# Hybrid layer: stick-breaking attention, pooling, spatial gating, then squared-ReLU feed-forward

A Trainium2 kernel in Tile, and a series of changes to it. Each change is traced through the code, then its result is given.

The kernel runs one layer over 512 tokens of width 1024. Weight chunks are loaded by DMA into `raw` tiles and split by ScalarE and VectorE into a high and a low `F32R` part (`whi`, `wlo`); `mm3` then forms each weight product from three matmuls into PSUM. Python generators chained in `work` give TensorE projection and gating steps between the stages of `attention`, which uses sigmoids, a reversed product scan and transposes. Most activations live in shared rings of 2 KiB slots (`main`, `out`, `tmp`, `nb`, `be`, `a`), and the eight PSUM banks are divided among the tags `mm`, `z`, `tr` and `av`. Tile orders every read and write through its dependencies and hands a slot on only after all accesses to its earlier tile are done.

## The reference

~~~python
import jax, jax.numpy as jnp
from jax import lax
import numpy as np
D_MODEL = 1024
BATCH = 1
SEQ = 512
DEPTH = 1
SB_HEADS = 8
SB_HEAD_DIM = 64
SB_WIDTH = SB_HEADS * SB_HEAD_DIM
SB_BLOCK = 128
POOL_WINDOWS = (2, 4, 8, 16)
POOL_GROUPS = 4
POOL_GROUP_DIM = 64
POOL_WIDTH = POOL_GROUPS * POOL_GROUP_DIM
GM_GROUPS = 4
GM_GROUP_DIM = 64
GM_WIDTH = GM_GROUPS * GM_GROUP_DIM
GM_CHUNK = 128
N_BRANCH = 3
D_FF = 4 * D_MODEL
RMS_EPS = 1e-6
IN_SIZES = (SB_WIDTH, SB_WIDTH, SB_WIDTH, POOL_WIDTH, GM_WIDTH, GM_WIDTH, N_BRANCH * D_MODEL)
D_IN = sum(IN_SIZES)
IN_SPLITS = tuple(int(s) for s in np.cumsum(IN_SIZES)[:-1])
kernel_name = "hybrid_stickbreak_pool_gmlp_block"
def rms_norm(x, gain):
    xf = x.astype(jnp.float32)
    y = xf * lax.rsqrt(jnp.mean(xf * xf, axis=-1, keepdims=True) + RMS_EPS)
    return (y * gain.astype(jnp.float32)).astype(x.dtype)
def stick_breaking_attention(q, k, v):
    B, S, H, Dh = q.shape
    scale = Dh ** -0.5
    outs = []
    for blk in range(S // SB_BLOCK):
        q0 = blk * SB_BLOCK
        q1 = q0 + SB_BLOCK
        qb = q[:, q0:q1]
        kb = k[:, :q1]
        vb = v[:, :q1]
        z = jnp.einsum('bthd,bshd->bhts', qb, kb).astype(jnp.float32) * scale
        t_idx = q0 + jnp.arange(SB_BLOCK)[:, None]
        s_idx = jnp.arange(q1)[None, :]
        strict = s_idx < t_idx
        log_not = jnp.where(strict, jax.nn.log_sigmoid(-z), 0.0)
        suffix = lax.cumsum(log_not, axis=3, reverse=True) - log_not
        a = jnp.where(strict, jnp.exp(jax.nn.log_sigmoid(z) + suffix), 0.0).astype(v.dtype)
        outs.append(jnp.einsum('bhts,bshd->bthd', a, vb))
    return jnp.concatenate(outs, axis=1)
def multiscale_pool(p, w_pool, pool_scale):
    B, S, _ = p.shape
    pg = p.reshape(B, S, POOL_GROUPS, POOL_GROUP_DIM)
    csum = jnp.cumsum(pg.astype(jnp.float32), axis=1)
    pos = jnp.arange(S, dtype=jnp.float32)
    pooled = []
    for g, w in enumerate(POOL_WINDOWS):
        cg = csum[:, :, g]
        shifted = jnp.pad(cg, ((0, 0), (w, 0), (0, 0)))[:, :S]
        count = jnp.minimum(pos + 1.0, float(w))[None, :, None]
        pooled.append((cg - shifted) / count - pg[:, :, g].astype(jnp.float32))
    pooled = jnp.stack(pooled, axis=2).astype(p.dtype)
    mixed = jnp.einsum('bsgc,gcd->bsgd', pooled, w_pool)
    return mixed.reshape(B, S, POOL_WIDTH) * pool_scale
def chunked_spatial_gating(u, v, gm_gain, w_spatial, b_spatial):
    B, S, _ = u.shape
    u = jax.nn.gelu(u)
    v = rms_norm(jax.nn.gelu(v), gm_gain)
    n_chunks = S // GM_CHUNK
    vc = v.reshape(B, n_chunks, GM_CHUNK, GM_GROUPS, GM_GROUP_DIM)
    causal = jnp.tril(jnp.ones((GM_CHUNK, GM_CHUNK), dtype=bool))
    ws = jnp.where(causal[None], w_spatial, 0.0).astype(v.dtype)
    mixed = jnp.einsum('gtp,bnpgc->bntgc', ws, vc) + b_spatial.T[:, :, None]
    return u * mixed.reshape(B, S, GM_WIDTH)
def setup_inputs(seed: int = 0) -> dict:
    key = jax.random.key(seed)
    ks = jax.random.split(key, 18)
    def nrm(k, shape, scale):
        return jax.random.normal(k, shape, jnp.float32) * scale
    def gain(k, shape):
        return 1.0 + 0.05 * jax.random.normal(k, shape, jnp.float32)
    return {
        "x": nrm(ks[0], (BATCH, SEQ, D_MODEL), 1.0),
        "w_in": nrm(ks[1], (DEPTH, D_MODEL, D_IN), D_MODEL ** -0.5),
        "w_pool": nrm(ks[2], (DEPTH, POOL_GROUPS, POOL_GROUP_DIM, POOL_GROUP_DIM), POOL_GROUP_DIM ** -0.5),
        "pool_scale": gain(ks[3], (DEPTH, POOL_WIDTH)),
        "gm_gain": gain(ks[4], (DEPTH, GM_WIDTH)),
        "w_spatial": nrm(ks[5], (DEPTH, GM_GROUPS, GM_CHUNK, GM_CHUNK), GM_CHUNK ** -0.5),
        "b_spatial": gain(ks[6], (DEPTH, GM_GROUPS, GM_CHUNK)),
        "w_br_sb": nrm(ks[7], (DEPTH, SB_WIDTH, D_MODEL), SB_WIDTH ** -0.5),
        "w_br_pool": nrm(ks[8], (DEPTH, POOL_WIDTH, D_MODEL), POOL_WIDTH ** -0.5),
        "w_br_gm": nrm(ks[9], (DEPTH, GM_WIDTH, D_MODEL), GM_WIDTH ** -0.5),
        "w_out": nrm(ks[10], (DEPTH, D_MODEL, D_MODEL), D_MODEL ** -0.5),
        "g_mix_pre": gain(ks[11], (DEPTH, D_MODEL)),
        "g_mix_post": gain(ks[12], (DEPTH, D_MODEL)),
        "g_ff_pre": gain(ks[13], (DEPTH, D_MODEL)),
        "g_ff_post": gain(ks[14], (DEPTH, D_MODEL)),
        "w_ff_in": nrm(ks[15], (DEPTH, D_MODEL, D_FF), D_MODEL ** -0.5),
        "w_ff_out": nrm(ks[16], (DEPTH, D_FF, D_MODEL), D_FF ** -0.5),
    }
def reference(x, w_in, w_pool, pool_scale, gm_gain, w_spatial, b_spatial, w_br_sb, w_br_pool,
              w_br_gm, w_out, g_mix_pre, g_mix_post, g_ff_pre, g_ff_post, w_ff_in, w_ff_out):
    B, S, D = x.shape
    for l in range(DEPTH):
        h = rms_norm(x, g_mix_pre[l])
        proj = h @ w_in[l]
        q, k, v, p_in, gm_u, gm_v, gate_in = jnp.split(proj, IN_SPLITS, axis=-1)
        o_sb = stick_breaking_attention(q.reshape(B, S, SB_HEADS, SB_HEAD_DIM),
                                        k.reshape(B, S, SB_HEADS, SB_HEAD_DIM),
                                        v.reshape(B, S, SB_HEADS, SB_HEAD_DIM)).reshape(B, S, SB_WIDTH)
        o_pool = multiscale_pool(p_in, w_pool[l], pool_scale[l])
        o_gm = chunked_spatial_gating(gm_u, gm_v, gm_gain[l], w_spatial[l], b_spatial[l])
        gates = jax.nn.sigmoid(gate_in.reshape(B, S, N_BRANCH, D))
        merged = (gates[:, :, 0] * (o_sb @ w_br_sb[l])
                  + gates[:, :, 1] * (o_pool @ w_br_pool[l])
                  + gates[:, :, 2] * (o_gm @ w_br_gm[l]))
        x = x + rms_norm(merged @ w_out[l], g_mix_post[l])
        h = rms_norm(x, g_ff_pre[l])
        ff = jnp.square(jax.nn.relu(h @ w_ff_in[l])) @ w_ff_out[l]
        x = x + rms_norm(ff, g_ff_post[l])
    return x
_drawn_inputs = setup_inputs
def setup_inputs(seed=0):
    import zlib
    import numpy as np
    out = dict(_drawn_inputs(seed))
    spreads = {}
    factors = {'gm_gain': 4.758, 'b_spatial': 3.078}
    for name, (base, spread) in spreads.items():
        noise = np.random.default_rng([zlib.crc32(name.encode()), seed]).standard_normal(out[name].shape)
        drawn = base * np.exp(spread * noise) if base else spread * noise
        out[name] = __import__('jax').numpy.asarray(drawn.astype(out[name].dtype))
    for name, factor in factors.items():
        out[name] = (out[name] * factor).astype(out[name].dtype)
    return out
~~~

## The kernel

This version passes the check below.

~~~python
from contextlib import ExitStack
from itertools import chain
import concourse.bass as bass
import concourse.tile as tile
from concourse import mybir
from concourse._compat import with_exitstack
from concourse.masks import make_identity
F32 = mybir.dt.float32
F32R = mybir.dt.float32r
BF16 = mybir.dt.bfloat16
I32 = mybir.dt.int32
AF = mybir.ActivationFunctionType
ALU = mybir.AluOpType
PSUM = bass.MemoryType.PSUM
P = 128
T = 512
D = 1024
NT = T // P
KD = D // P
HEADS = 8
DH = 64
FF = 4096
EPS = 1e-6
GELU_C = 0.044715
GELU_S = 1.5957691216057308
C_Q, C_K, C_V, C_P, C_U, C_GV, C_G = 0, 512, 1024, 1536, 1792, 2048, 2304
CHUNK = 1024
AHEAD = 3
RAW, HL = 3, 6
FILLS = (2, 1, 2, 6)
WARM = 13
V_ORDER = [("x", 0), ("w",), (0, 0), ("x", 1), ("w",), (0, 1), (1, 0), (1, 1), ("w",), (0, 2), (1, 2),
           ("x", 2), (2, 0), (2, 1), (2, 2), ("w",), (0, 3), (1, 3), (2, 3), ("x", 3), (3, 0), (3, 1),
           (3, 2), (3, 3)]
@with_exitstack
def trunk_layer(ctx: ExitStack, tc: tile.TileContext, x, w_in, w_pool, pool_scale, gm_gain,
                w_spatial, b_spatial, w_br_sb, w_br_pool, w_br_gm, w_out, g_mix_pre,
                g_mix_post, g_ff_pre, g_ff_post, w_ff_in, w_ff_out, out):
    nc = tc.nc
    x2 = x[0]
    o2 = out[0]
    cst = ctx.enter_context(tc.tile_pool(name="cst", bufs=1))
    wp = ctx.enter_context(tc.tile_pool(name="wp", bufs=1))
    sb = ctx.enter_context(tc.tile_pool(name="sb", bufs=1))
    sm = ctx.enter_context(tc.tile_pool(name="sm", bufs=4))
    RINGS = {"main": 18, "out": 16, "tmp": 12, "nb": 2, "be": 2, "a": 4}
    def slot(ring, name, dt=F32):
        return sb.tile([P, T], dt, name=name, tag=ring, bufs=RINGS[ring])
    w_in_k = w_in[0].rearrange("(k p) n -> p k n", p=P)
    w_out_k = w_out[0].rearrange("(k p) n -> p k n", p=P)
    ff_in_k = w_ff_in[0].rearrange("(k p) n -> p k n", p=P)
    ff_out_k = w_ff_out[0].rearrange("(k p) n -> p k n", p=P)
    br_sb_k = w_br_sb[0].rearrange("(k p) n -> p k n", p=P)
    br_pool_k = w_br_pool[0].rearrange("(k p) n -> p k n", p=P)
    br_gm_k = w_br_gm[0].rearrange("(k p) n -> p k n", p=P)
    plan = []
    def plan_cols(w, c0, n=256):
        first = len(plan)
        for k in range(0, w.shape[1], CHUNK // n):
            plan.append([w[:, k:k + CHUNK // n, c0:c0 + n]])
        return range(first, len(plan))
    use = {}
    use["v"] = plan_cols(w_in_k, C_V, 512)
    def plan_qk(hp):
        first = len(plan)
        for w0 in (C_Q, C_K):
            plan.append([w_in_k[:, :, w0 + hp * P:w0 + hp * P + P]])
        return range(first, len(plan))
    use["qk0"] = plan_qk(0)
    use["qk1"] = plan_qk(1)
    use["u"] = plan_cols(w_in_k, C_U)
    use["qk2"] = plan_qk(2)
    use["gv"] = plan_cols(w_in_k, C_GV)
    use["qk3"] = plan_qk(3)
    use["p"] = plan_cols(w_in_k, C_P)
    PARTS = 2
    def plan_part(dd):
        for b in (1, 2):
            use["g", b, dd] = plan_cols(w_in_k, C_G + b * D + dd * 256)
        use["br", dd] = range(len(plan), len(plan) + 1)
        plan.append([br_pool_k[:, :, dd * 256:dd * 256 + 256],
                     br_gm_k[:, :, dd * 256:dd * 256 + 256]])
    for dd in range(PARTS):
        plan_part(dd)
    for dd in range(KD // 2):
        if dd >= PARTS:
            plan_part(dd)
        use["g", 0, dd] = plan_cols(w_in_k, C_G + dd * 256)
        use["sb", dd] = range(len(plan), len(plan) + 1)
        plan.append([br_sb_k[:, :, dd * 256:dd * 256 + 256]])
    for hf in range(2):
        use["wo", hf] = plan_cols(w_out_k, hf * 512, 512)
    NB = 4
    FT = FF // P // NB
    for b in range(NB):
        for f in range(0, FT, 2):
            use["f1", b, f] = plan_cols(ff_in_k, (b * FT + f) * P)
        for hf in range(2):
            use["f2", b, hf] = plan_cols(ff_out_k[:, b * FT:(b + 1) * FT, :], hf * 512, 512)
    loaded, made = [], []
    def load_chunk():
        raw = wp.tile([P, CHUNK], F32, name="raw", bufs=RAW)
        at = 0
        for v in plan[len(loaded)]:
            _, a, b = v.shape
            nc.sync.dma_start(raw[:, at:at + a * b].rearrange("p (a b) -> p a b", a=a), v)
            at += a * b
        loaded.append(raw)
    def split_chunk():
        if len(loaded) == len(made):
            load_chunk()
        raw = loaded[len(made)]
        hi = wp.tile([P, CHUNK], F32R, name="whi", bufs=HL)
        lo = wp.tile([P, CHUNK], F32R, name="wlo", bufs=HL)
        nc.scalar.copy(hi, raw)
        nc.vector.tensor_sub(lo, raw, hi.bitcast(F32))
        at = 0
        outs = []
        for v in plan[len(made)]:
            _, a, b = v.shape
            outs.append(tuple(t[:, at:at + a * b].rearrange("p (a b) -> p a b", a=a)
                              for t in (hi, lo)))
            at += a * b
        made.append(outs)
    def weights(key):
        r = use[key]
        while len(made) < min(len(plan), r.stop + AHEAD):
            split_chunk()
        return [made[i] for i in r]
    def by_k(chunks):
        return [(h[:, k, :], l[:, k, :]) for (h, l), in chunks for k in range(h.shape[1])]
    def split(src, hi, lo, scale=None):
        if scale is None:
            nc.scalar.copy(hi, src)
            nc.vector.tensor_sub(lo, src, hi.bitcast(F32))
        else:
            nc.scalar.activation(hi, src, AF.Copy, scale=scale)
            nc.vector.scalar_tensor_tensor(lo, src, scale, hi.bitcast(F32), ALU.mult,
                                           ALU.subtract)
    def mm3(ps, left, right, first, last):
        (lh, ll), (rh, rl) = left, right
        nc.tensor.matmul(ps, lhsT=lh, rhs=rh, start=first, stop=False)
        nc.tensor.matmul(ps, lhsT=lh, rhs=rl, start=False, stop=False)
        nc.tensor.matmul(ps, lhsT=ll, rhs=rh, start=False, stop=last)
    def cut(pair, s):
        return pair[0][:, s], pair[1][:, s]
    def rstd(ssq, n, name):
        v = sm.tile([P, 1], F32, name=name + "v")
        nc.vector.tensor_scalar(v, ssq, 1.0 / n, EPS, ALU.mult, ALU.add)
        r = sm.tile([P, 1], F32, name=name + "r")
        nc.gpsimd.tensor_tensor(r, v, mhalf, ALU.pow)
        return r
    def rstd2(two, name):
        s = sm.tile([P, 1], F32, name=name + "s")
        nc.vector.tensor_add(s, two[:, 0:1], two[:, 1:2])
        return rstd(s, D, name)
    def square_sum(src, acc):
        nc.scalar.activation(slot("tmp", "junk"), src, AF.Square, accum_out=acc)
    def norm(xt, gain):
        two = sm.tile([P, 2], F32, name="n2")
        for g in range(2):
            square_sum(xt[g], two[:, g:g + 1])
        r = rstd2(two, "n")
        hn = []
        for g in range(2):
            hn.append(slot("tmp", "hn"))
            nc.vector.scalar_tensor_tensor(hn[g], xt[g], r, gain[g], ALU.mult, ALU.mult)
        return hn
    def transpose_to(hn, hT, t, banks):
        for g in range(2):
            pt = banks(g).rearrange("p (j t) -> p j t", j=4)
            for j in range(4):
                nc.tensor.transpose(pt[:, j, :], hn[g][:, j * P:(j + 1) * P], ident)
            ks, ts_ = slice(4 * g, 4 * g + 4), slice(t * P, (t + 1) * P)
            split(pt, hT[0][:, ks, ts_], hT[1][:, ks, ts_])
    def load_x(t, ring):
        xt = [slot(ring, "xt") for _ in range(2)]
        for g in range(2):
            nc.sync.dma_start(xt[g], x2[t * P:(t + 1) * P, g * T:(g + 1) * T])
        return xt
    def bcast_row(src, tiles):
        for g, t in enumerate(tiles):
            n = t.shape[1]
            nc.sync.dma_start(
                t, src[g * n:(g + 1) * n].rearrange("(o n) -> o n", o=1).broadcast_to([P, n]))
        return tiles
    psum = ctx.enter_context(tc.tile_pool(name="psum", bufs=1, space=PSUM))
    def bank(tag, name, dt=F32):
        return psum.tile([P, T], dt, name=name, tag=tag,
                         bufs={"mm": 3, "z": 2, "tr": 2, "av": 1}[tag])
    xts = [None] * NT
    xts[0] = load_x(0, "out")
    gpre = bcast_row(g_mix_pre[0], [slot("nb", "gpre") for _ in range(2)])
    load_chunk()
    xts[1] = load_x(1, "out")
    load_chunk()
    load_chunk()
    xts[2] = load_x(2, "out")
    load_chunk()
    xts[3] = load_x(3, "out")
    warm = slot("a", "warm").bitcast(BF16)[:, :T]
    nc.vector.memset(warm, 0.0)
    wps = bank("av", "warm")
    for _ in range(WARM):
        nc.tensor.matmul(wps, lhsT=warm[:, :P], rhs=warm, start=True, stop=True)
    ident = cst.tile([P, P], F32, name="ident")
    make_identity(nc, ident)
    mhalf = cst.tile([P, 1], F32, name="mhalf")
    nc.gpsimd.memset(mhalf, -0.5)
    zeros = cst.tile([P, 1], F32, name="zeros")
    nc.gpsimd.memset(zeros, 0.0)
    def act_pair():
        return tuple(sb.tile([P, KD, T], F32R, name=f"hT{n}", tag=f"hT{n}", bufs=1)
                     for n in range(2))
    if True:
        hT = act_pair()
        def h_at(k, ts_=slice(0, T)):
            return hT[0][:, k, ts_], hT[1][:, k, ts_]
        vT = [None] * NT
        psv = [None] * NT
        def v_part(t, c):
            if c == 0:
                psv[t] = bank("mm", "psv")
            wk = by_k([made[c]])
            for j, w in enumerate(wk):
                k = c * len(wk) + j
                mm3(psv[t], h_at(k, slice(t * P, (t + 1) * P)), w, k == 0, k == KD - 1)
            if c == len(use["v"]) - 1:
                vT[t] = [slot("main", "v", F32R).rearrange("p (h a d) -> p h a d", h=4, a=2)
                         for _ in range(2)]
                for g in range(2):
                    split(psv[t][:, g * 256:(g + 1) * 256].rearrange("p (h d) -> p h d", h=4),
                          vT[t][g][:, :, 0, :], vT[t][g][:, :, 1, :])
        def norm_tile(t):
            transpose_to(norm(xts[t], gpre), hT, t, lambda g: bank("z", "trx"))
        for step in V_ORDER:
            if step[0] == "x":
                norm_tile(step[1])
            elif step[0] == "w":
                split_chunk()
            else:
                v_part(*step)
        def proj(wk, c):
            ps = bank("mm", "psc")
            for k in range(KD):
                mm3(ps, cut(wk[k], slice(c, c + P)), h_at(k), k == 0, k == KD - 1)
                yield
            return ps
        oT = [None] * 4
        qk = [None] * 4
        HALF = (slice(0, DH), slice(DH, P))
        def qk_pair(hp):
            cq, ck = weights(f"qk{hp}")
            up, dn = HALF
            ps = yield from proj(by_k([cq]), 0)
            xq = [slot("main", "xq", F32R) for _ in range(2)]
            ql = slot("tmp", "ql", F32R)
            nc.scalar.copy(xq[0], ps)
            nc.vector.tensor_sub(ql, ps, xq[0].bitcast(F32))
            nc.scalar.copy(xq[1][dn, :], ps[dn, :])
            nc.scalar.copy(xq[0][dn, :], ql[up, :])
            nc.scalar.copy(xq[1][up, :], ql[dn, :])
            ps = yield from proj(by_k([ck]), 0)
            kh = [slot("main", "kh", F32R) for _ in range(2)]
            kl = slot("main", "kl", F32R)
            nc.scalar.copy(kh[0], ps)
            nc.vector.tensor_sub(kl, ps, kh[0].bitcast(F32))
            nc.scalar.copy(kh[1][up, :], ps[dn, :])
            nc.scalar.copy(kh[1][dn, :], ps[dn, :])
            nc.scalar.copy(kh[0][dn, :], ps[up, :])
            qk[hp] = xq, kh, kl
        def stick_scores(hp, i):
            xq, kh, kl = qk[hp]
            n = (i + 1) * P
            tsl = slice(i * P, n)
            zs = [bank("z", "z") for _ in range(2)]
            for j in range(2):
                nc.tensor.matmul(zs[j][:, :n], lhsT=xq[j][:, tsl], rhs=kh[j][:, :n], start=True,
                                 stop=False)
            for j in range(2):
                nc.tensor.matmul(zs[j][:, :n], lhsT=xq[j][HALF[j], tsl], rhs=kl[HALF[j], :n],
                                 start=False, stop=True)
            res = []
            for j in range(2):
                nb, be = slot("nb", "nb"), slot("be", "be")
                nc.scalar.activation(nb[:, :n], zs[j][:, :n], AF.Sigmoid, scale=-0.125)
                nc.scalar.activation(be[:, :n], zs[j][:, :n], AF.Sigmoid, scale=0.125)
                for tile_, fill in ((nb, 1.0), (be, 0.0)):
                    nc.gpsimd.affine_select(tile_[:, n - P:n], tile_[:, n - P:n], [[-1, P]],
                                            ALU.is_ge, fill, base=-1, channel_multiplier=1)
                nc.vector.tensor_tensor_scan(nb[:, :n][:, ::-1], nb[:, :n][:, ::-1],
                                             zeros.broadcast_to([P, n]), 1.0, ALU.mult, ALU.add)
                nc.vector.tensor_mul(be[:, :n - 1], be[:, :n - 1], nb[:, 1:n])
                res.append(be)
            return res
        def stick_transpose(i, be):
            pt = bank("tr", "pt").rearrange("p (s t) -> p s t", s=NT)
            for s in range(i + 1):
                nc.tensor.transpose(pt[:, s, :], be[:, s * P:(s + 1) * P], ident)
            parts = []
            for s0 in range(0, i + 1, 2):
                s1 = min(s0 + 2, i + 1)
                a = slot("a", "a", F32R).rearrange("p (s a t) -> p s a t", s=2, a=2)
                split(pt[:, s0:s1, :], a[:, :s1 - s0, 0, :], a[:, :s1 - s0, 1, :])
                parts.append(a)
            return parts
        def stick_values(hp, i, parts, of):
            av = bank("av", "av").rearrange("p (j a t) -> p j a t", j=2, a=2)
            for j in range(2):
                hd = 2 * hp + j
                for s in range(i + 1):
                    vv = vT[s][hd // 4][:, hd % 4, :, :].rearrange("p a d -> p (a d)")
                    nc.tensor.matmul(av[:, j, :, :], lhsT=vv, rhs=parts[j][s // 2][:, s % 2, :, :],
                                     start=s == 0, stop=s == i)
            low = slot("tmp", "low")[:DH, :2 * P].rearrange("p (j t) -> p j t", j=2)
            nc.scalar.copy(low, av[DH:P, :, 0, :])
            nc.vector.tensor_add(low, av[0:DH, :, 0, :], low)
            for j in range(2):
                nc.vector.tensor_add(of[HALF[j], i * P:(i + 1) * P], av[0:DH, j, 1, :],
                                     low[:, j, :])
        def attention(fill):
            units = [(hp, i) for hp in range(4) for i in range(NT)]
            be = parts = of = None
            for u in range(len(units) + 1):
                if u:
                    hp0, i0 = units[u - 1]
                    parts = []
                    for j in range(2):
                        parts.append(stick_transpose(i0, be[j]))
                        fill(FILLS[j])
                if u < len(units):
                    hp, i = units[u]
                    while qk[hp] is None:
                        fill(1)
                    be = stick_scores(hp, i)
                fill(FILLS[2])
                if u:
                    if i0 == 0:
                        of = slot("tmp", "of")
                    stick_values(hp0, i0, parts, of)
                    if i0 == NT - 1:
                        oT[hp0] = slot("out", "oh", F32R), slot("out", "ol", F32R)
                        split(of, *oT[hp0])
                fill(FILLS[3])
        wsr = slot("tmp", "wsr").rearrange("p (g t) -> p g t", g=4)
        nc.sync.dma_start(wsr, w_spatial[0].rearrange("g t p -> t g p"))
        bsp = cst.tile([P, 2, P], F32, name="bsp")
        for g in range(4):
            nc.sync.dma_start(bsp[(g % 2) * DH:(g % 2) * DH + DH, g // 2, :],
                              b_spatial[0, g:g + 1, :].broadcast_to([DH, P]))
        gmg, = bcast_row(gm_gain[0], [cst.tile([P, 256], F32, name="gmg")])
        wsp = slot("out", "wsh", F32R), slot("out", "wsl", F32R)
        def spatial_weights():
            pw = bank("tr", "pw").rearrange("p (g t) -> p g t", g=4)
            for g in range(4):
                nc.tensor.transpose(pw[:, g, :], wsr[:, g, :], ident)
            wsf = slot("tmp", "wsf")
            nc.scalar.copy(wsf, pw.rearrange("p g t -> p (g t)"))
            nc.gpsimd.affine_select(wsf.rearrange("p (g t) -> p g t", g=4),
                                    wsf.rearrange("p (g t) -> p g t", g=4), [[0, 4], [1, P]],
                                    ALU.is_ge, 0.0, base=0, channel_multiplier=-1)
            split(wsf, *wsp)
        def gelu(dst, ps):
            q, s = slot("tmp", "ge0"), slot("tmp", "ge1")
            nc.scalar.activation(q, ps, AF.Square, scale=GELU_C ** 0.5)
            nc.vector.scalar_tensor_tensor(q, q, 1.0, ps, ALU.add, ALU.mult)
            nc.scalar.activation(s, q, AF.Sigmoid, scale=GELU_S)
            nc.vector.tensor_mul(dst, s, ps)
        gu = [None] * 2
        gm = [None] * 2
        vn = [None] * 2
        def gating_u():
            wk = by_k(weights("u"))
            for a in range(2):
                ps = yield from proj(wk, a * P)
                gu[a] = slot("tmp", "gu")
                gelu(gu[a], ps)
        def gating_v():
            wk = by_k(weights("gv"))
            for b in range(2):
                ps = bank("mm", "psgv")
                for c in range(2):
                    t = 2 * b + c
                    for k in range(KD):
                        mm3(ps[:, c * 256:(c + 1) * 256], h_at(k, slice(t * P, (t + 1) * P)),
                            wk[k], k == 0, k == KD - 1)
                        if k % 2:
                            yield
                gv = slot("tmp", "gv")
                gelu(gv, ps)
                for c in range(2):
                    cs = slice(c * 256, (c + 1) * 256)
                    ssq = sm.tile([P, 1], F32, name="gssq")
                    nc.scalar.activation(slot("tmp", "junk")[:, :256], gv[:, cs], AF.Square,
                                         accum_out=ssq)
                    r = rstd(ssq, 256, "g")
                    nc.vector.scalar_tensor_tensor(gv[:, cs], gv[:, cs], r, gmg, ALU.mult,
                                                   ALU.mult)
                vn[b] = slot("out", "vnh", F32R), slot("out", "vnl", F32R)
                split(gv, *vn[b])
        def gating_mix():
            for a in range(2):
                og = slot("tmp", "og")
                for b in range(2):
                    ps = bank("mm", "pmix")
                    for c in range(2):
                        cs = slice(c * 256 + a * P, c * 256 + a * P + P)
                        mm3(ps[:, c * 256:(c + 1) * 256], cut(vn[b], cs),
                            cut(wsp, slice(a * 256, (a + 1) * 256)), True, True)
                    yield
                    pv = ps.rearrange("p (c g t) -> p c g t", c=2, g=2)
                    for j in range(2):
                        rs = slice(j * DH, (j + 1) * DH)
                        nc.vector.tensor_add(
                            og[rs, b * 256:(b + 1) * 256].rearrange("p (c t) -> p c t", c=2),
                            pv[rs, :, j, :], bsp[rs, a:a + 1, :].broadcast_to([DH, 2, P]))
                nc.vector.tensor_mul(og, og, gu[a])
                gm[a] = slot("out", "gmh", F32R), slot("out", "gml", F32R)
                split(og, *gm[a])
        pool = [None] * 2
        wpb = slot("a", "wpb")[:, :2 * P].rearrange("p (a d) -> p a d", a=2)
        wph = cst.tile([P, 2, P], F32R, name="wph")
        wpl = cst.tile([P, 2, P], F32R, name="wpl")
        psc = cst.tile([P, 2], F32, name="psc")
        inv = cst.tile([P, 2, 16], F32, name="inv")
        nc.gpsimd.memset(wpb, 0.0)
        for g in range(4):
            rs = slice((g % 2) * DH, (g % 2) * DH + DH)
            nc.sync.dma_start(wpb[rs, g // 2, rs], w_pool[0, g])
        nc.sync.dma_start(psc, pool_scale[0].rearrange("(a p o) -> p a o", p=P, o=1))
        def pool_constants():
            cnt_i = cst.tile([P, 16], I32, name="cnt_i")
            nc.gpsimd.iota(cnt_i, [[1, 16]], base=1, channel_multiplier=0)
            for g in range(4):
                rs = slice((g % 2) * DH, (g % 2) * DH + DH)
                nc.vector.tensor_scalar(inv[rs, g // 2, :], cnt_i[rs, :], float(2 << g), None,
                                        ALU.min)
            nc.vector.reciprocal(inv, inv)
            split(wpb, wph, wpl)
        pooled_p = [None] * 2
        def pooling():
            wk = by_k(weights("p"))
            for a in range(2):
                tok = slot("tmp", "tok")
                ps = yield from proj(wk, a * P)
                nc.scalar.copy(tok, ps)
                def shifted_add(src, step, rows):
                    dst = slot("tmp", "win")
                    nc.vector.tensor_add(dst[rows, step:], src[rows, step:], src[rows, :-step])
                    nc.vector.tensor_copy(dst[rows, :step], src[rows, :step])
                    if rows.start:
                        nc.vector.tensor_copy(dst[:rows.start, :], src[:rows.start, :])
                    return dst
                every, upper = slice(0, P), slice(DH, P)
                cur = tok
                for step, rows in (((1, every), (2, every), (4, every), (8, upper)) if a else
                                   ((1, every), (2, upper))):
                    cur = shifted_add(cur, step, rows)
                pooled = slot("tmp", "pooled")
                for j in range(2):
                    rs = slice(j * DH, (j + 1) * DH)
                    nc.vector.scalar_tensor_tensor(pooled[rs, :], cur[rs, :],
                                                   1.0 / float(2 << (2 * a + j)), tok[rs, :],
                                                   ALU.mult, ALU.subtract)
                first = sm.tile([P, 16], F32, name="first")
                nc.vector.tensor_mul(first, cur[:, :16], inv[:, a, :])
                nc.vector.tensor_sub(pooled[:, :16], first, tok[:, :16])
                pooled_p[a] = slot("tmp", "ph", F32R), slot("tmp", "pl", F32R)
                split(pooled, *pooled_p[a])
        def pool_mix():
            for a in range(2):
                mx = bank("mm", "psm")
                mm3(mx, (wph[:, a, :], wpl[:, a, :]), pooled_p[a], True, True)
                yield
                pool[a] = slot("out", "plh", F32R), slot("out", "pll", F32R)
                split(mx, *pool[a], scale=psc[:, a:a + 1])
        accs = [None] * KD
        mT = [None] * KD
        def gate(b, dd):
            wk = by_k(weights(("g", b, dd)))
            res = []
            for e in range(2):
                ps = yield from proj(wk, e * P)
                sg = slot("tmp", "sg")
                nc.scalar.activation(sg, ps, AF.Sigmoid)
                res.append(sg)
            return res
        def branch(w, e, rhs, sg):
            ps = bank("mm", "psb")
            for k in range(len(rhs)):
                mm3(ps, cut((w[0][:, k, :], w[1][:, k, :]), slice(e * P, (e + 1) * P)), rhs[k],
                    k == 0, k == len(rhs) - 1)
                yield
            nc.vector.tensor_mul(sg, ps, sg)
        def merge_two(dd):
            s1 = yield from gate(1, dd)
            if dd == 0:
                yield from pool_mix()
            s2 = yield from gate(2, dd)
            (bp, bg), = weights(("br", dd))
            for e in range(2):
                yield from branch(bp, e, pool, s1[e])
                yield from branch(bg, e, gm, s2[e])
                nc.vector.tensor_add(s1[e], s1[e], s2[e])
                accs[2 * dd + e] = s1[e]
        def merge_attention(dd):
            s0 = yield from gate(0, dd)
            (bs,), = weights(("sb", dd))
            for e in range(2):
                d = 2 * dd + e
                yield from branch(bs, e, oT, s0[e])
                nc.vector.tensor_add(s0[e], accs[d], s0[e])
                mT[d] = slot("main", "mh", F32R), slot("main", "ml", F32R)
                split(s0[e], *mT[d])
        def run(work):
            for _ in work:
                pass
        work = chain(qk_pair(1), gating_u(), qk_pair(2), gating_v(), qk_pair(3), gating_mix(), pooling(),
                     *[merge_two(dd) for dd in range(PARTS)])
        def fill(n):
            for _ in range(n):
                next(work, None)
        run(qk_pair(0))
        spatial_weights()
        pool_constants()
        attention(fill)
        run(work)
        for dd in range(KD // 2):
            if dd >= PARTS:
                run(merge_two(dd))
            run(merge_attention(dd))
    x1 = [load_x(t, "out") for t in range(NT)]
    gpost = bcast_row(g_mix_post[0], [slot("nb", "gpost") for _ in range(2)])
    gfpre = bcast_row(g_ff_pre[0], [slot("be", "gfpre") for _ in range(2)])
    gfpost = bcast_row(g_ff_post[0], [slot("a", "gfpost") for _ in range(2)])
    SETS = {"mm": ("mm", "mm", "mm", "av"), "acc": ("z", "z", "tr", "tr")}
    def bank4(which, i, name):
        return bank(SETS[which][i % 4], name)
    def token_gemm(lhs, key, which, done, by_token, between=None):
        wk = by_k(weights(key))
        n = len(wk)
        ps = [None] * NT
        step = n if by_token else CHUNK // 512
        for k0 in range(0, n, step):
            for t in range(NT):
                if k0 == 0:
                    ps[t] = bank4(which, t, "acc")
                ts_ = slice(t * P, (t + 1) * P)
                for k in range(k0, k0 + step):
                    mm3(ps[t], cut(lhs[k], ts_), wk[k], k == 0, k == n - 1)
                    if between and k == n // 2 - 1:
                        between(t)
                if k0 + step == n:
                    done(t, ps[t])
    h2 = act_pair()
    def finish_token(t, two, yg):
        r = rstd2(two, "p")
        for g in range(2):
            nc.vector.scalar_tensor_tensor(x1[t][g], yg[g], r, x1[t][g], ALU.mult, ALU.add)
    ygs = [[None, None] for _ in range(NT)]
    hns = [None] * NT
    twos = [cst.tile([P, 2], F32, name=f"two{t}") for t in range(NT)]
    def out_done(hf):
        def done(t, ps):
            square_sum(ps, twos[t][:, hf:hf + 1])
            ygs[t][hf] = slot("out", "yg")
            nc.vector.tensor_mul(ygs[t][hf], ps, gpost[hf])
            if hf and t != 2:
                settle(t)
        return done
    def settle(t):
        finish_token(t, twos[t], ygs[t])
        hns[t] = norm(x1[t], gfpre)
    def turn(t):
        transpose_to(hns[t], h2, t, lambda g: bank4("acc", 2 * t + g, "trx"))
    def turn_before(t):
        if t >= 2:
            turn(t - 2)
        if t == 3:
            settle(2)
    token_gemm(mT, ("wo", 0), "acc", out_done(0), False)
    token_gemm(mT, ("wo", 1), "mm", out_done(1), True, turn_before)
    def ff_in(ps, wk, e, ts_):
        for k in range(KD):
            mm3(ps[:, ts_], cut(wk[k], slice(e * P, (e + 1) * P)),
                (h2[0][:, k, ts_], h2[1][:, k, ts_]), k == 0, k == KD - 1)
    def ff_act(ps):
        rl = slot("tmp", "rl")
        nc.scalar.activation(rl, ps, AF.Relu)
        nc.vector.tensor_mul(rl, rl, rl)
        a = slot("main", "ah", F32R), slot("main", "al", F32R)
        split(rl, *a)
        return a
    ys = [[None, None] for _ in range(NT)]
    for b in range(NB):
        aT = []
        first = 0
        if b == 0:
            first = 4
            halves = slice(0, T // 2), slice(T // 2, T)
            wks = [by_k(weights(("f1", b, f))) for f in (0, 2)]
            pss = [bank4("mm", f, "psf") for f in range(first)]
            for f in range(first):
                ff_in(pss[f], wks[f // 2], f % 2, halves[0])
                if f % 2:
                    turn(2 + f // 2)
            for f in range(first):
                ff_in(pss[f], wks[f // 2], f % 2, halves[1])
                aT.append(ff_act(pss[f]))
        for f in range(first, FT):
            if f % 2 == 0:
                wk = by_k(weights(("f1", b, f)))
            ps = bank4("mm", f, "psf")
            ff_in(ps, wk, f % 2, slice(0, T))
            aT.append(ff_act(ps))
        def ff_done(hf, b=b):
            def done(t, ps):
                if b == 0:
                    ys[t][hf] = slot("out", "ys")
                    nc.scalar.copy(ys[t][hf], ps)
                else:
                    nc.vector.tensor_add(ys[t][hf], ps, ys[t][hf])
                if b == NB - 1:
                    square_sum(ys[t][hf], twos[t][:, hf:hf + 1])
                    nc.vector.tensor_mul(ys[t][hf], ys[t][hf], gfpost[hf])
                    if hf:
                        finish_token(t, twos[t], ys[t])
                        for g in range(2):
                            nc.sync.dma_start(o2[t * P:(t + 1) * P, g * T:(g + 1) * T], x1[t][g])
            return done
        for hf in range(2):
            token_gemm(aT, ("f2", b, hf), ("acc", "mm")[hf], ff_done(hf), b == NB - 1 and hf == 1)
_INS = ["x", "w_in", "w_pool", "pool_scale", "gm_gain", "w_spatial", "b_spatial", "w_br_sb",
        "w_br_pool", "w_br_gm", "w_out", "g_mix_pre", "g_mix_post", "g_ff_pre", "g_ff_post",
        "w_ff_in", "w_ff_out"]
_OUTS = [((1, 512, 1024), "float32")]
def kernel(**inputs):
    import numpy as _np
    import concourse.bacc as _bacc
    import concourse.tile as _tile
    from concourse import mybir as _mybir
    from concourse.bass_utils import run_bass_kernel_spmd as _run
    nc = _bacc.Bacc("TRN2", target_bir_lowering=False, num_devices=1)
    arrays, args = {}, []
    for name in _INS:
        a = _np.ascontiguousarray(inputs[name])
        arrays[f"in_{name}_dram"] = a
        args.append(nc.dram_tensor(f"in_{name}_dram", a.shape, _mybir.dt.from_np(a.dtype),
                                   kind="ExternalInput").ap())
    for i, (shape, dtype) in enumerate(_OUTS):
        dt = _mybir.dt.from_np(_np.dtype(dtype))
        args.append(nc.dram_tensor(f"out_{i}_dram", shape, dt, kind="ExternalOutput").ap())
    with _tile.TileContext(nc, schedule_with_timeline_sim=True) as tc:
        trunk_layer(tc, *args)
    r = _run(nc, [arrays], core_ids=[0])
    return r.results[0]["out_0_dram"]
~~~

## The check

Each version is built for the chip and then run in the instruction-level simulator with its race detector on. The run must end, and the outputs must be finite and agree with the reference within bounds. A version can fail by a data race (a PSUM bank conflict among them), a semaphore race, a deadlock, NaN or inf, wrong values, a read of memory that it has not written, or a refusal by the build. The simulator fills memory that was never written with NaN and refuses most reads of bytes that still belong to an earlier tile. Tile gives a tile its slot at its first write; tiles of one tag take their slots in the order in which the code first writes them, while other ready work may be reordered; a deadlock over slots is found when the kernel is built.

## Change 1, to the kernel above

~~~diff
--- before.py
+++ after.py
@@ -43,7 +43,7 @@
     wp = ctx.enter_context(tc.tile_pool(name="wp", bufs=1))
     sb = ctx.enter_context(tc.tile_pool(name="sb", bufs=1))
     sm = ctx.enter_context(tc.tile_pool(name="sm", bufs=4))
-    RINGS = {"main": 18, "out": 16, "tmp": 12, "nb": 2, "be": 2, "a": 4}
+    RINGS = {"main": 18, "out": 16, "tmp": 13, "nb": 2, "be": 2, "a": 4}
     def slot(ring, name, dt=F32):
         return sb.tile([P, T], dt, name=name, tag=ring, bufs=RINGS[ring])
     w_in_k = w_in[0].rearrange("(k p) n -> p k n", p=P)
@@ -99,7 +99,7 @@
             use["f2", b, hf] = plan_cols(ff_out_k[:, b * FT:(b + 1) * FT, :], hf * 512, 512)
     loaded, made = [], []
     def load_chunk():
-        raw = wp.tile([P, CHUNK], F32, name="raw", bufs=RAW)
+        raw = wp.tile([P, CHUNK], F32, name="raw", bufs=4)
         at = 0
         for v in plan[len(loaded)]:
             _, a, b = v.shape
~~~

The change gives the `tmp` ring a thirteenth slot and the `raw` weight-staging tile a fourth buffer, and leaves every instruction as it was. Two things are to be checked: whether the tiles of `cst`, `wp`, `sb` and `sm` together still fit in one SBUF partition, and whether each `raw` buffer is reloaded only after both reads of it in `split_chunk` have finished.

A slot is `[P, T]` in `F32`, so 2 KiB per partition. With `"tmp": 13` the rings count 18 + 16 + 13 + 2 + 2 + 4 = 55 slots, which is 110 KiB, and `act_pair` adds `hT0` and `hT1` at 8 × 512 × 4 bytes, 32 KiB together. In `wp`, four `raw`, six `whi` and six `wlo` tiles of 4 KiB make 64 KiB. In `cst`, `ident` takes 0.5 KiB and `bsp`, `gmg`, `wph` and `wpl` take 1 KiB each.

The Trainium skill's SBUF page gives about 208 KiB usable per partition. `cst` and `wp` are entered before `sb` and leave at most 139.5 KiB, while `sb` wants 110 + 32. The sum is 210.5 KiB before `sm` is counted, so `sb` cannot be placed.

Each `raw` tile is read by `nc.scalar.copy(hi, raw)` and by the `tensor_sub` into `lo`. Tile releases the slot after both, so reloading is ordered. The build refuses the kernel for space alone.

Verdict: the build refuses it.

Result: the version was refused by the build.

~~~text
ValueError: Not enough space for pool "sb" with 142 kb per partition, max_allocated=0 in MemoryType.SB. There was 138.9375 kb per partition left
  Pool allocated at kernel.py:44
  line 654, in kernel: trunk_layer(tc, *args)
~~~

## Change 2, to the kernel above

~~~diff
--- before.py
+++ after.py
@@ -650,7 +650,7 @@
     for i, (shape, dtype) in enumerate(_OUTS):
         dt = _mybir.dt.from_np(_np.dtype(dtype))
         args.append(nc.dram_tensor(f"out_{i}_dram", shape, dt, kind="ExternalOutput").ap())
-    with _tile.TileContext(nc, schedule_with_timeline_sim=True) as tc:
+    with _tile.TileContext(nc, linearize=True) as tc:
         trunk_layer(tc, *args)
     r = _run(nc, [arrays], core_ids=[0])
     return r.results[0]["out_0_dram"]
~~~

The change builds the kernel under `TileContext(nc, linearize=True)` in place of `schedule_with_timeline_sim=True`, so instructions keep the order in which the code writes them. Two things are to be checked: whether every tile of the `tmp` ring finds a slot freed by readers written earlier, and whether the `raw`, `whi` and `wlo` tiles that `load_chunk` and `weights` write ahead of use find theirs likewise.

The first `tmp` tile is `junk`, written by `square_sum` inside `norm`, which step `("x", 0)` of `V_ORDER` reaches. All the opening loads stand before that loop, so the twelve `tmp` slots are still empty there, and this ring does not decide.

`load_chunk()` is called four times before the loop: after `gpre`, twice after `xts[1]`, and after `xts[2]`. Each call writes a `raw` tile, and `RAW` is 3. The only readers of `raw` are the copy and the `tensor_sub` in `split_chunk`, first called at the first `("w",)`. The fourth DMA therefore waits for one of three slots. A slot is freed only by those two reads, and written order keeps them behind the fourth DMA. The circle is closed.

`whi` and `wlo` hold a second one. `weights(("wo", 0))` reaches `r.stop + AHEAD`, so its four chunks and three more stand before the matmuls that free the first, with `HL` at 6. That line comes long after the opening loads, so `raw` stops the build first.

Verdict: it deadlocks.

Result: the version deadlocked.

~~~text
DeadlockException: Deadlock detected!
Tile raw_92 (needed by I-93, InstDMACopy from kernel.py::106) is waiting for a slot of tag 'raw' (without tag= or offset=, a tile's tag is its name) of pool 'wp' (bufs=3); all of that tag's slots are held by raw_78, raw_84, raw_86.
If the tiles on a line above must be live at the same time, raise bufs= for their tag or give some of them another tag.
  line 653, in kernel: with _tile.TileContext(nc, linearize=True) as tc:
~~~

## Change 3, to the kernel above

~~~diff
--- before.py
+++ after.py
@@ -263,11 +263,11 @@
             ps = yield from proj(by_k([ck]), 0)
             kh = [slot("main", "kh", F32R) for _ in range(2)]
             kl = slot("main", "kl", F32R)
-            nc.scalar.copy(kh[0], ps)
-            nc.vector.tensor_sub(kl, ps, kh[0].bitcast(F32))
-            nc.scalar.copy(kh[1][up, :], ps[dn, :])
-            nc.scalar.copy(kh[1][dn, :], ps[dn, :])
-            nc.scalar.copy(kh[0][dn, :], ps[up, :])
+            for j in range(2):
+                own, other = HALF[j], HALF[1 - j]
+                nc.scalar.copy(kh[j][own, :], ps[own, :])
+                nc.vector.tensor_sub(kl[own, :], ps[own, :], kh[j][own, :].bitcast(F32))
+                nc.scalar.copy(kh[j][other, :], ps[own, :])
             qk[hp] = xq, kh, kl
         def stick_scores(hp, i):
             xq, kh, kl = qk[hp]
@@ -312,12 +312,12 @@
                     vv = vT[s][hd // 4][:, hd % 4, :, :].rearrange("p a d -> p (a d)")
                     nc.tensor.matmul(av[:, j, :, :], lhsT=vv, rhs=parts[j][s // 2][:, s % 2, :, :],
                                      start=s == 0, stop=s == i)
-            low = slot("tmp", "low")[:DH, :2 * P].rearrange("p (j t) -> p j t", j=2)
-            nc.scalar.copy(low, av[DH:P, :, 0, :])
-            nc.vector.tensor_add(low, av[0:DH, :, 0, :], low)
+            low = slot("tmp", "low")[:DH, :].rearrange("p (j a t) -> p j a t", j=2, a=2)
+            nc.scalar.copy(low, av[DH:P])
+            nc.vector.tensor_add(low, av[0:DH], low)
             for j in range(2):
-                nc.vector.tensor_add(of[HALF[j], i * P:(i + 1) * P], av[0:DH, j, 1, :],
-                                     low[:, j, :])
+                nc.vector.tensor_add(of[HALF[j], i * P:(i + 1) * P], low[:, j, 0, :],
+                                     low[:, j, 1, :])
         def attention(fill):
             units = [(hp, i) for hp in range(4) for i in range(NT)]
             be = parts = of = None
~~~

The change builds `kh` and `kl` one head half at a time from `ps`, and makes `low` hold the sum of both partition halves of `av` before its two parts are added into `of`. Two things are to be checked: whether both halves of each `kh[j]` and of `kl` hold what the matmuls of `stick_scores` read, and whether `low` sums the right products of `av` for each head.

`ps` holds one head in partitions 0–63 and the next in 64–127. For `j` = 0, `own` is the first half: the copy fills it in `kh[0]`, the `tensor_sub` writes its residual into the same half of `kl`, and the last copy puts the same rows in the other half of `kh[0]`. `j` = 1 mirrors this. So `kh[j]` carries head `j`'s high part in all 128 partitions, and `kl` each head's residual in its own half. `stick_scores` contracts `xq[j]`, high part and residual, with `kh[j]`, then `HALF[j]` alone with `kl`, as it needs.

In `av`, partitions 0–63 come from the high part of `v` and 64–127 from the low part; index `a` picks the high or low attention weights. Copying `av[DH:P]` and adding `av[0:DH]` leaves (high + low) of `v` times high weights in `low[:, j, 0, :]`, and times low weights in `low[:, j, 1, :]`. Their sum in `HALF[j]` of `of` is all four products of head `j`. Both addends start at partition 0, one quadrant.

Verdict: it passes the check.

Result: the version passed the check.

## Change 4, on top of change 3

~~~diff
--- before.py
+++ after.py
@@ -43,7 +43,7 @@
     wp = ctx.enter_context(tc.tile_pool(name="wp", bufs=1))
     sb = ctx.enter_context(tc.tile_pool(name="sb", bufs=1))
     sm = ctx.enter_context(tc.tile_pool(name="sm", bufs=4))
-    RINGS = {"main": 18, "out": 16, "tmp": 12, "nb": 2, "be": 2, "a": 4}
+    RINGS = {"main": 18, "out": 16, "tmp": 13, "nb": 2, "be": 2, "a": 4}
     def slot(ring, name, dt=F32):
         return sb.tile([P, T], dt, name=name, tag=ring, bufs=RINGS[ring])
     w_in_k = w_in[0].rearrange("(k p) n -> p k n", p=P)
@@ -99,7 +99,7 @@
             use["f2", b, hf] = plan_cols(ff_out_k[:, b * FT:(b + 1) * FT, :], hf * 512, 512)
     loaded, made = [], []
     def load_chunk():
-        raw = wp.tile([P, CHUNK], F32, name="raw", bufs=RAW)
+        raw = wp.tile([P, CHUNK], F32, name="raw", bufs=4)
         at = 0
         for v in plan[len(loaded)]:
             _, a, b = v.shape
@@ -110,8 +110,8 @@
         if len(loaded) == len(made):
             load_chunk()
         raw = loaded[len(made)]
-        hi = wp.tile([P, CHUNK], F32R, name="whi", bufs=HL)
-        lo = wp.tile([P, CHUNK], F32R, name="wlo", bufs=HL)
+        hi = wp.tile([P, CHUNK], F32R, name="whi", bufs=5)
+        lo = wp.tile([P, CHUNK], F32R, name="wlo", bufs=5)
         nc.scalar.copy(hi, raw)
         nc.vector.tensor_sub(lo, raw, hi.bitcast(F32))
         at = 0
@@ -190,7 +190,9 @@
                          bufs={"mm": 3, "z": 2, "tr": 2, "av": 1}[tag])
     xts = [None] * NT
     xts[0] = load_x(0, "out")
-    gpre = bcast_row(g_mix_pre[0], [slot("nb", "gpre") for _ in range(2)])
+    grow = [slot("nb", "grow")[:1, :] for _ in range(2)]
+    for g in range(2):
+        nc.scalar.dma_start(grow[g], g_mix_pre[:, g * T:(g + 1) * T])
     load_chunk()
     xts[1] = load_x(1, "out")
     load_chunk()
@@ -207,12 +209,17 @@
     make_identity(nc, ident)
     mhalf = cst.tile([P, 1], F32, name="mhalf")
     nc.gpsimd.memset(mhalf, -0.5)
+    ones = cst.tile([1, P], F32, name="ones")
+    nc.gpsimd.memset(ones, 1.0)
     zeros = cst.tile([P, 1], F32, name="zeros")
     nc.gpsimd.memset(zeros, 0.0)
     def act_pair():
         return tuple(sb.tile([P, KD, T], F32R, name=f"hT{n}", tag=f"hT{n}", bufs=1)
                      for n in range(2))
     if True:
+        gpre = [bank("tr", "gpre") for _ in range(2)]
+        for g in range(2):
+            nc.tensor.matmul(gpre[g], lhsT=ones, rhs=grow[g], start=True, stop=True)
         hT = act_pair()
         def h_at(k, ts_=slice(0, T)):
             return hT[0][:, k, ts_], hT[1][:, k, ts_]
@@ -251,15 +258,12 @@
         HALF = (slice(0, DH), slice(DH, P))
         def qk_pair(hp):
             cq, ck = weights(f"qk{hp}")
-            up, dn = HALF
             ps = yield from proj(by_k([cq]), 0)
             xq = [slot("main", "xq", F32R) for _ in range(2)]
-            ql = slot("tmp", "ql", F32R)
-            nc.scalar.copy(xq[0], ps)
-            nc.vector.tensor_sub(ql, ps, xq[0].bitcast(F32))
-            nc.scalar.copy(xq[1][dn, :], ps[dn, :])
-            nc.scalar.copy(xq[0][dn, :], ql[up, :])
-            nc.scalar.copy(xq[1][up, :], ql[dn, :])
+            for j in range(2):
+                own, other = HALF[j], HALF[1 - j]
+                nc.scalar.copy(xq[j][own, :], ps[own, :])
+                nc.vector.tensor_sub(xq[j][other, :], ps[own, :], xq[j][own, :].bitcast(F32))
             ps = yield from proj(by_k([ck]), 0)
             kh = [slot("main", "kh", F32R) for _ in range(2)]
             kl = slot("main", "kl", F32R)
@@ -362,8 +366,9 @@
             split(wsf, *wsp)
         def gelu(dst, ps):
             q, s = slot("tmp", "ge0"), slot("tmp", "ge1")
-            nc.scalar.activation(q, ps, AF.Square, scale=GELU_C ** 0.5)
-            nc.vector.scalar_tensor_tensor(q, q, 1.0, ps, ALU.add, ALU.mult)
+            nc.scalar.activation(q, ps, AF.Square)
+            nc.vector.tensor_scalar(q, q, GELU_C, 1.0, ALU.mult, ALU.add)
+            nc.vector.tensor_mul(q, q, ps)
             nc.scalar.activation(s, q, AF.Sigmoid, scale=GELU_S)
             nc.vector.tensor_mul(dst, s, ps)
         gu = [None] * 2
@@ -418,7 +423,7 @@
                 gm[a] = slot("out", "gmh", F32R), slot("out", "gml", F32R)
                 split(og, *gm[a])
         pool = [None] * 2
-        wpb = slot("a", "wpb")[:, :2 * P].rearrange("p (a d) -> p a d", a=2)
+        wpb = cst.tile([P, 2, P], F32, name="wpb")
         wph = cst.tile([P, 2, P], F32R, name="wph")
         wpl = cst.tile([P, 2, P], F32R, name="wpl")
         psc = cst.tile([P, 2], F32, name="psc")
@@ -565,19 +570,15 @@
             square_sum(ps, twos[t][:, hf:hf + 1])
             ygs[t][hf] = slot("out", "yg")
             nc.vector.tensor_mul(ygs[t][hf], ps, gpost[hf])
-            if hf and t != 2:
-                settle(t)
+            if hf:
+                finish_token(t, twos[t], ygs[t])
+                hns[t] = norm(x1[t], gfpre)
         return done
-    def settle(t):
-        finish_token(t, twos[t], ygs[t])
-        hns[t] = norm(x1[t], gfpre)
     def turn(t):
         transpose_to(hns[t], h2, t, lambda g: bank4("acc", 2 * t + g, "trx"))
     def turn_before(t):
         if t >= 2:
             turn(t - 2)
-        if t == 3:
-            settle(2)
     token_gemm(mT, ("wo", 0), "acc", out_done(0), False)
     token_gemm(mT, ("wo", 1), "mm", out_done(1), True, turn_before)
     def ff_in(ps, wk, e, ts_):
@@ -650,7 +651,7 @@
     for i, (shape, dtype) in enumerate(_OUTS):
         dt = _mybir.dt.from_np(_np.dtype(dtype))
         args.append(nc.dram_tensor(f"out_{i}_dram", shape, dt, kind="ExternalOutput").ap())
-    with _tile.TileContext(nc, schedule_with_timeline_sim=True) as tc:
+    with _tile.TileContext(nc) as tc:
         trunk_layer(tc, *args)
     r = _run(nc, [arrays], core_ids=[0])
     return r.results[0]["out_0_dram"]
~~~

The change resizes the `tmp`, `raw`, `whi` and `wlo` rings, broadcasts `gpre` by matmul into PSUM, rewrites the `xq` and `gelu` steps, moves `wpb`, settles every token at once and drops the timeline scheduling. Two things are to be checked: whether five `whi` and `wlo` buffers cover all chunks in use at once, and whether `gpre` keeps its `tr` banks until the last `norm_tile` has read it.

Chunks are used in `plan` order, and a gate or branch needs one or two. The `by_token` calls, `("wo", 1)` and the last `f2`, reread four chunks for each token, and `wks` holds two keys of two. `weights` also asks for `AHEAD` chunks, but a split that finds five slots held waits while ready matmuls on older chunks go ahead. No matmul group needs more than four chunks together, so five suffice.

`gpre` fills both `tr` banks, 512 `F32` columns each. The `norm` calls read it; their transposes use `z` and the `v_part` sums use `mm`. The next `tr` tile is `pw`, which receives a bank only after the readers of `gpre` there, and no `norm_tile` depends on `pw`.

Space is 56 KiB in `wp`, 142 in `sb`, about 6.5 in `cst` and under 2 in `sm`, below the 208 of the Trainium skill's SBUF page. `xq[j]` still holds its head's high part and residual, `q` is still `ps` + `GELU_C` · `ps`³, and every `hns[t]` is set before its `turn(t)`.

Verdict: it passes the check.

Result: the version passed the check.

## Change 5, to the kernel above

~~~diff
--- before.py
+++ after.py
@@ -43,7 +43,7 @@
     wp = ctx.enter_context(tc.tile_pool(name="wp", bufs=1))
     sb = ctx.enter_context(tc.tile_pool(name="sb", bufs=1))
     sm = ctx.enter_context(tc.tile_pool(name="sm", bufs=4))
-    RINGS = {"main": 18, "out": 16, "tmp": 12, "nb": 2, "be": 2, "a": 4}
+    RINGS = {"main": 18, "out": 16, "tmp": 13, "nb": 2, "be": 2, "a": 4}
     def slot(ring, name, dt=F32):
         return sb.tile([P, T], dt, name=name, tag=ring, bufs=RINGS[ring])
     w_in_k = w_in[0].rearrange("(k p) n -> p k n", p=P)
@@ -99,7 +99,7 @@
             use["f2", b, hf] = plan_cols(ff_out_k[:, b * FT:(b + 1) * FT, :], hf * 512, 512)
     loaded, made = [], []
     def load_chunk():
-        raw = wp.tile([P, CHUNK], F32, name="raw", bufs=RAW)
+        raw = wp.tile([P, CHUNK], F32, name="raw", bufs=4)
         at = 0
         for v in plan[len(loaded)]:
             _, a, b = v.shape
@@ -362,8 +362,9 @@
             split(wsf, *wsp)
         def gelu(dst, ps):
             q, s = slot("tmp", "ge0"), slot("tmp", "ge1")
-            nc.scalar.activation(q, ps, AF.Square, scale=GELU_C ** 0.5)
-            nc.vector.scalar_tensor_tensor(q, q, 1.0, ps, ALU.add, ALU.mult)
+            nc.scalar.activation(q, ps, AF.Square)
+            nc.vector.tensor_scalar(q, q, GELU_C, 1.0, ALU.mult, ALU.add)
+            nc.vector.tensor_mul(q, q, ps)
             nc.scalar.activation(s, q, AF.Sigmoid, scale=GELU_S)
             nc.vector.tensor_mul(dst, s, ps)
         gu = [None] * 2
~~~

The change adds one `tmp` slot and one `raw` buffer, and computes the cubic term of `gelu` with an unscaled square, a `tensor_scalar` and a `tensor_mul`. Two things are to be checked: whether the new steps leave in `q` the argument that the `Sigmoid` with `GELU_S` expects, and whether all pools with the larger rings fit in the SBUF space of a partition.

`Square` without a scale leaves `ps`² in `q`. `tensor_scalar` multiplies by `GELU_C` and adds 1.0, and `tensor_mul` by `ps` gives `ps` + 0.044715 · `ps`³. `Sigmoid` with `GELU_S`, which is 2 · sqrt(2/π), and the last product with `ps` give the tanh form of gelu that the reference uses. Each VectorE step reads at most one PSUM operand, and the values at this place are right.

The pools decide. `wp` now holds four `raw` tiles beside six `whi` and six `wlo`, sixteen tiles of 1024 × 4 bytes, 64 KiB. The large `cst` tiles, `ident`, `bsp`, `gmg`, `wph` and `wpl`, need 0.5 + 4 × 1 = 4.5 KiB. The rings in `sb` count 55 slots of 2 KiB, 110 KiB, and the `hT0` and `hT1` tags add 2 × 16 KiB.

By the Trainium skill's SBUF page about 208 KiB of a partition is usable. After `cst` and `wp` no more than 139.5 KiB remain for the 110 + 32 KiB of `sb`. The total passes 210 KiB even without `sm`, so the build cannot place `sb` and refuses.

Verdict: the build refuses it.

Result: the version was refused by the build.

~~~text
ValueError: Not enough space for pool "sb" with 142 kb per partition, max_allocated=0 in MemoryType.SB. There was 138.9375 kb per partition left
  Pool allocated at kernel.py:44
  line 655, in kernel: trunk_layer(tc, *args)
~~~
